# Key decay products of the HGRN2 level scan moved from the Vector engine to GpSimd

A Trainium2 kernel in raw Bass, reviewed for correctness before it was run.

## The reference

~~~python
import math
import jax, jax.numpy as jnp
from jax import lax
import numpy as np
D_MODEL = 1024
BATCH = 1
SEQ = 128
DEPTH = 2
DEC_BATCH = 1
DEC_SEQ = 256
PAST_LEN = 128
GRID_W = 64
N_EVEN = (DEPTH + 1) // 2
N_ODD = DEPTH // 2
D_A = D_MODEL // 2
D_B = D_MODEL - D_A
A_HEADS = 4
A_DK = D_A // A_HEADS
A_DV = D_A // A_HEADS
B_HEADS = 8
B_DH = D_B // B_HEADS
NA_ROWS = 8
NA_COLS = 16
CHUNK = 32
Q_BLOCK = 128
CONV_W = 3
D_FF = ((8 * D_MODEL // 3 + 127) // 128) * 128
N_MOD = 9
AB_IN = 5 * D_A + 3 * D_B
EPS = 1e-6
LB_MAX = 1.0 - 1e-4
kernel_name = "hybrid_hgrn2_natten_shortconv_diffusion_step"
def rmsnorm(x, g):
    xf = x.astype(jnp.float32)
    y = xf * lax.rsqrt(jnp.mean(xf * xf, axis=-1, keepdims=True) + EPS)
    return (y * g.astype(jnp.float32)).astype(x.dtype)
def adaln(cond, w, b):
    return (jax.nn.silu(cond) @ w + b)[:, None, :]
def mod_chunk(mod, i):
    return mod[..., i * D_MODEL:(i + 1) * D_MODEL]
def pre_norm(x, mod, j, g):
    return rmsnorm(x, g) * (1 + mod_chunk(mod, 3 * j + 1)) + mod_chunk(mod, 3 * j)
def post_residual(x, out, mod, j, g, w):
    return x + w * mod_chunk(mod, 3 * j + 2) * rmsnorm(out, g)
def swiglu(h, w_in, w_out):
    gate, up = jnp.split(h @ w_in, 2, axis=-1)
    return (jax.nn.silu(gate) * up) @ w_out
def hgrn2_lower_bounds(a_lb):
    p = jax.nn.softmax(a_lb.astype(jnp.float32), axis=0)
    return jnp.clip(jnp.cumsum(p, axis=0) - p[0], 0.0, LB_MAX)
def hgrn2_forget(z, lb):
    f = lb + (1.0 - lb) * jax.nn.sigmoid(z)
    log_f = jnp.maximum(jnp.log1p(-lb) + jax.nn.log_sigmoid(z), jnp.log(jnp.maximum(f, 1e-30)))
    k = (1.0 - lb) * jax.nn.sigmoid(-z)
    return log_f, k
def chunk_scan(q, k, v, log_f, s0):
    Bn, L, H, _ = q.shape
    n = L // CHUNK
    def chunks(t):
        return t.reshape(Bn, n, CHUNK, H, t.shape[-1]).transpose(1, 0, 3, 2, 4)
    causal = jnp.tril(jnp.ones((CHUNK, CHUNK), dtype=bool))[:, :, None]
    def step(S, blk):
        qc, kc, vc, gc = blk
        b = jnp.cumsum(gc, axis=2)
        diff = jnp.where(causal, b[:, :, :, None, :] - b[:, :, None, :, :], -jnp.inf)
        decay = jnp.exp(diff)
        att = jnp.einsum('bhtk,bhsk,bhtsk->bhts', qc, kc, decay)
        o = jnp.einsum('bhts,bhsv->bhtv', att, vc) + jnp.einsum('bhtk,bhkv->bhtv', qc * jnp.exp(b), S)
        b_end = b[:, :, -1:, :]
        S = (jnp.exp(b_end[:, :, 0, :])[..., None] * S
             + jnp.einsum('bhsk,bhsv->bhkv', kc * jnp.exp(b_end - b), vc))
        return S, o
    S, o = lax.scan(step, s0, (chunks(q), chunks(k), chunks(v), chunks(log_f)))
    return o.transpose(1, 0, 3, 2, 4).reshape(Bn, L, H, -1), S
def hgrn2_mixer(a_q, a_ffw, a_fbw, a_i, a_g, lb, gnorm, s0):
    Bn, L, _ = a_q.shape
    def heads(t):
        return t.astype(jnp.float32).reshape(Bn, L, A_HEADS, -1)
    q, v = heads(a_q), heads(a_i)
    logf_f, k_f = hgrn2_forget(heads(a_ffw), lb[0].reshape(A_HEADS, A_DK))
    logf_b, k_b = hgrn2_forget(heads(a_fbw), lb[1].reshape(A_HEADS, A_DK))
    o_f, s_f = chunk_scan(q, k_f, v, logf_f, s0[:, 0])
    def flip(t):
        return jnp.flip(t, axis=1)
    o_b, s_b = chunk_scan(flip(q), flip(k_b), flip(v), flip(logf_b), s0[:, 1])
    o = rmsnorm(o_f + flip(o_b), gnorm).reshape(Bn, L, D_A)
    o = o * jax.nn.silu(a_g.astype(jnp.float32))
    return o.astype(a_q.dtype), jnp.stack([s_f, s_b], axis=1)
def na_heads(t):
    Bn, L, _ = t.shape
    return t.reshape(Bn, L, B_HEADS, B_DH).transpose(0, 2, 1, 3)
def context_attention(q, k, v):
    Bn, H, L, dh = q.shape
    nb = L // Q_BLOCK
    scale = 1.0 / math.sqrt(dh)
    qb = q.reshape(Bn, H, nb, Q_BLOCK, dh).transpose(2, 0, 1, 3, 4)
    def blk(qi):
        s = jnp.einsum('bhqd,bhkd->bhqk', qi, k).astype(jnp.float32) * scale
        p = jax.nn.softmax(s, axis=-1).astype(v.dtype)
        return jnp.einsum('bhqk,bhkd->bhqd', p, v)
    o = lax.map(blk, qb)
    return o.transpose(1, 2, 0, 3, 4).reshape(Bn, H, L, dh)
def neighbourhood_attention(q, k, v, ck, cv, rpb):
    Bn, H, L, dh = q.shape
    rows = L // GRID_W
    wr = min(NA_ROWS, rows)
    scale = 1.0 / math.sqrt(dh)
    r = jnp.arange(rows)
    key_rows = jnp.clip(r - wr // 2, 0, rows - wr)[:, None] + jnp.arange(wr)[None, :]
    col = jnp.arange(GRID_W)
    c0 = jnp.clip(col - NA_COLS // 2, 0, GRID_W - NA_COLS)
    col_ok = (col[None, :] >= c0[:, None]) & (col[None, :] < c0[:, None] + NA_COLS)
    qg = q.reshape(Bn, H, rows, GRID_W, dh)
    kg = k.reshape(Bn, H, rows, GRID_W, dh)[:, :, key_rows]
    vg = v.reshape(Bn, H, rows, GRID_W, dh)[:, :, key_rows]
    s_loc = jnp.einsum('bhrqd,bhrjkd->bhrqjk', qg, kg).astype(jnp.float32) * scale
    r_idx = (key_rows - r[:, None] + NA_ROWS - 1)[:, None, :, None]
    c_idx = jnp.clip(col[None, :] - col[:, None], -(NA_COLS - 1), NA_COLS - 1) + NA_COLS - 1
    bias = rpb.astype(jnp.float32)[:, r_idx, c_idx[None, :, None, :]]
    s_loc = jnp.where(col_ok[:, None, :], s_loc + bias[None], -jnp.inf)
    s_loc = s_loc.reshape(Bn, H, rows, GRID_W, wr * GRID_W)
    s_ctx = jnp.einsum('bhrqd,bhcd->bhrqc', qg, ck).astype(jnp.float32) * scale
    p = jax.nn.softmax(jnp.concatenate([s_loc, s_ctx], axis=-1), axis=-1)
    p_loc = p[..., :wr * GRID_W].reshape(Bn, H, rows, GRID_W, wr, GRID_W).astype(v.dtype)
    p_ctx = p[..., wr * GRID_W:].astype(v.dtype)
    o = (jnp.einsum('bhrqjk,bhrjkd->bhrqd', p_loc, vg)
         + jnp.einsum('bhrqc,bhcd->bhrqd', p_ctx, cv))
    return o.reshape(Bn, H, L, dh)
def split_even(p):
    idx = [D_A, 2 * D_A, 3 * D_A, 4 * D_A, 5 * D_A, 5 * D_A + D_B, 5 * D_A + 2 * D_B]
    return jnp.split(p, idx, axis=-1)
def even_mixer_context(h, w_in, w_out, lb, gnorm):
    Bn, L, _ = h.shape
    a_q, a_ff, a_fb, a_i, a_g, b_q, b_k, b_v = split_even(h @ w_in)
    s0 = jnp.zeros((Bn, 2, A_HEADS, A_DK, A_DV), jnp.float32)
    o_a, s_fin = hgrn2_mixer(a_q, a_ff, a_fb, a_i, a_g, lb, gnorm, s0)
    q, k, v = na_heads(b_q), na_heads(b_k), na_heads(b_v)
    o_b = context_attention(q, k, v).transpose(0, 2, 1, 3).reshape(Bn, L, D_B)
    out = jnp.concatenate([o_a, o_b], axis=-1) @ w_out
    return out, s_fin, k, v
def even_mixer_latent(h, w_in, w_out, lb, gnorm, rpb, s_ctx, k_ctx, v_ctx):
    Bn, L, _ = h.shape
    a_q, a_ff, a_fb, a_i, a_g, b_q, b_k, b_v = split_even(h @ w_in)
    o_a, _ = hgrn2_mixer(a_q, a_ff, a_fb, a_i, a_g, lb, gnorm, s_ctx.astype(jnp.float32))
    o_b = neighbourhood_attention(na_heads(b_q), na_heads(b_k), na_heads(b_v), k_ctx, v_ctx, rpb)
    o_b = o_b.transpose(0, 2, 1, 3).reshape(Bn, L, D_B)
    return jnp.concatenate([o_a, o_b], axis=-1) @ w_out
def conv_mixer(h, w_in, conv_w, w_out):
    L = h.shape[1]
    b_gate, c_gate, xin = jnp.split(h @ w_in, 3, axis=-1)
    u = jnp.pad(c_gate * xin, ((0, 0), (CONV_W // 2, CONV_W // 2), (0, 0)))
    y = sum(conv_w[j] * u[:, j:j + L] for j in range(CONV_W))
    return (b_gate * y) @ w_out
def setup_inputs(seed: int = 0) -> dict:
    key = jax.random.key(seed)
    ks = jax.random.split(key, 24)
    D = D_MODEL
    def nrm(k, shape, s):
        return jax.random.normal(k, shape, jnp.float32) * s
    return {
        'x_prompt': nrm(ks[0], (BATCH, SEQ, D), 1.0),
        'x_sample': nrm(ks[1], (DEC_BATCH, DEC_SEQ, D), 1.0),
        'c': nrm(ks[2], (DEC_BATCH, D), 1.0),
        'state_hgrn': nrm(ks[3], (DEC_BATCH, N_EVEN, 2, A_HEADS, A_DK, A_DV), 0.5),
        'cache_k': nrm(ks[4], (DEC_BATCH, N_EVEN, B_HEADS, PAST_LEN, B_DH), 1.0),
        'cache_v': nrm(ks[5], (DEC_BATCH, N_EVEN, B_HEADS, PAST_LEN, B_DH), 1.0),
        'c_ctx': nrm(ks[6], (D,), 1.0),
        'mod_w': nrm(ks[7], (DEPTH, D, N_MOD * D), D ** -0.5),
        'mod_b': nrm(ks[8], (DEPTH, N_MOD * D), 0.02),
        'norm_pre': 1.0 + nrm(ks[9], (DEPTH, 3, D), 0.02),
        'norm_post': 1.0 + nrm(ks[10], (DEPTH, 3, D), 0.02),
        'ffn_w_in': nrm(ks[11], (DEPTH, 2, D, 2 * D_FF), D ** -0.5),
        'ffn_w_out': nrm(ks[12], (DEPTH, 2, D_FF, D), D_FF ** -0.5),
        'ab_w_in': nrm(ks[13], (N_EVEN, D, AB_IN), D ** -0.5),
        'ab_w_out': nrm(ks[14], (N_EVEN, D_A + D_B, D), (D_A + D_B) ** -0.5),
        'a_lb': nrm(ks[15], (N_EVEN, 2, D_A), 1.0),
        'a_gnorm': 1.0 + nrm(ks[16], (N_EVEN, A_DV), 0.02),
        'b_rpb': nrm(ks[17], (N_EVEN, B_HEADS, 2 * NA_ROWS - 1, 2 * NA_COLS - 1), 0.1),
        'cv_w_in': nrm(ks[18], (N_ODD, D, 3 * D), D ** -0.5),
        'cv_conv': nrm(ks[19], (N_ODD, CONV_W, D), CONV_W ** -0.5),
        'cv_w_out': nrm(ks[20], (N_ODD, D, D), D ** -0.5),
    }
def reference(x_prompt, x_sample, c, state_hgrn, cache_k, cache_v, c_ctx, mod_w, mod_b,
              norm_pre, norm_post, ffn_w_in, ffn_w_out, ab_w_in, ab_w_out, a_lb, a_gnorm,
              b_rpb, cv_w_in, cv_conv, cv_w_out):
    lb_all = hgrn2_lower_bounds(a_lb)
    xp, xs = x_prompt, x_sample
    new_s, new_k, new_v = [], [], []
    for l in range(DEPTH):
        mod_p = adaln(c_ctx[None, :], mod_w[l], mod_b[l])
        mod_s = adaln(c, mod_w[l], mod_b[l])
        xp = post_residual(xp, swiglu(pre_norm(xp, mod_p, 0, norm_pre[l, 0]), ffn_w_in[l, 0], ffn_w_out[l, 0]),
                           mod_p, 0, norm_post[l, 0], 0.5)
        xs = post_residual(xs, swiglu(pre_norm(xs, mod_s, 0, norm_pre[l, 0]), ffn_w_in[l, 0], ffn_w_out[l, 0]),
                           mod_s, 0, norm_post[l, 0], 0.5)
        hp = pre_norm(xp, mod_p, 1, norm_pre[l, 1])
        hs = pre_norm(xs, mod_s, 1, norm_pre[l, 1])
        j = l // 2
        if l % 2 == 0:
            op, s_fin, k_ctx, v_ctx = even_mixer_context(hp, ab_w_in[j], ab_w_out[j], lb_all[j], a_gnorm[j])
            new_s.append(s_fin)
            new_k.append(k_ctx)
            new_v.append(v_ctx)
            os_ = even_mixer_latent(hs, ab_w_in[j], ab_w_out[j], lb_all[j], a_gnorm[j], b_rpb[j],
                                    state_hgrn[:, j], cache_k[:, j], cache_v[:, j])
        else:
            op = conv_mixer(hp, cv_w_in[j], cv_conv[j], cv_w_out[j])
            os_ = conv_mixer(hs, cv_w_in[j], cv_conv[j], cv_w_out[j])
        xp = post_residual(xp, op, mod_p, 1, norm_post[l, 1], 1.0)
        xs = post_residual(xs, os_, mod_s, 1, norm_post[l, 1], 1.0)
        xp = post_residual(xp, swiglu(pre_norm(xp, mod_p, 2, norm_pre[l, 2]), ffn_w_in[l, 1], ffn_w_out[l, 1]),
                           mod_p, 2, norm_post[l, 2], 0.5)
        xs = post_residual(xs, swiglu(pre_norm(xs, mod_s, 2, norm_pre[l, 2]), ffn_w_in[l, 1], ffn_w_out[l, 1]),
                           mod_s, 2, norm_post[l, 2], 0.5)
    state_hgrn_new = jnp.stack(new_s, axis=1)
    cache_k_new = jnp.stack(new_k, axis=1)
    cache_v_new = jnp.stack(new_v, axis=1)
    return (xp, xs, state_hgrn_new, cache_k_new, cache_v_new)
_drawn_inputs = setup_inputs
def setup_inputs(seed=0):
    import zlib
    import numpy as np
    out = dict(_drawn_inputs(seed))
    spreads = {}
    factors = {'norm_post': 2.95, 'a_gnorm': 4.979, 'b_rpb': 5.025}
    for name, (base, spread) in spreads.items():
        noise = np.random.default_rng([zlib.crc32(name.encode()), seed]).standard_normal(out[name].shape)
        drawn = base * np.exp(spread * noise) if base else spread * noise
        out[name] = __import__('jax').numpy.asarray(drawn.astype(out[name].dtype))
    for name, factor in factors.items():
        out[name] = (out[name] * factor).astype(out[name].dtype)
    return out
~~~

## The kernel before

This version passed the check below.

Parts that the change does not touch are left out, as marked.

~~~python
from contextlib import ExitStack
import numpy as np
import concourse.bass as bass
from concourse import mybir
P = 128
D_MODEL, SEQ, DEC_SEQ, DEPTH = 1024, 128, 256, 2
NT = SEQ + DEC_SEQ
GROUPS = ((0, SEQ), (SEQ, NT))
KD = D_MODEL // P
D_FF = 2816
KF = D_FF // P
D_A = D_MODEL // 2
HEADS_A, HEADS_B, DH = 4, 8, 64
AB_IN = 8 * D_A
GRID_W, NA_COLS, NA_ROWS, ROWS = 64, 16, 8, DEC_SEQ // 64
RPB_W, RPB_H = 2 * NA_COLS - 1, 2 * NA_ROWS - 1
TOKS = NT // P
UNITS = HEADS_A * TOKS
EPS = 1e-6
LB_MAX = 1.0 - 1e-4
LEVELS = 7
PADDED = NT + 3
RING = 6
NEG = -1e30
# ... lines 25 to 27 left out
ALU = mybir.AluOpType
ACT = mybir.ActivationFunctionType
AX = mybir.AxisListType
PAR_MOD, PAR_PRE, PAR_POST, PAR_CONV, PAR_LB, PAR_GN, PAR_COND = 0, 144, 192, 240, 264, 272, 273
PAR_ROWS = 289
SUBLAYERS = (("ffn", 0), ("even", 0), ("ffn", 1), ("ffn", 2), ("odd", 0), ("ffn", 3))
HALF = (0.5, 1.0, 0.5, 0.5, 1.0, 0.5)
BETWEEN = ("modB", "modD", "modE", "modH", "modJ")
MOD_GROUPS = {"mod0": 2, "modA": 1, "modK": 1, "modL": 1, "modB": 1, "modC": 6, "modD": 1, "modE": 1, "modG": 1,
# ... lines 37 to 40 left out
MOD_BANK = [7, 6, 7, 3, 2, 6, 3, 3, 3, 3, 3, 3, 6, 6, 7, 6, 0, 6]
IN_SLOTS = {"ffn": 22, "even": 16, "odd": 12}
OUT_SLOTS = {"ffn": 12, "even": 4, "odd": 4}
def between(s):
    return first_group(BETWEEN[s - 1])
def constants():
    s = np.arange(P)[:, None]
    t = np.arange(P)[None, :]
    masks = np.zeros((P, LEVELS, P), np.int32)
    for lv in range(LEVELS):
        b = 1 << lv
        masks[:, lv] = (s // (2 * b) == t // (2 * b)) & (s // b != t // b)
# ... lines 53 to 92 left out
def trunk(nc, x_prompt, x_sample, c, state_hgrn, cache_k, cache_v, c_ctx, mod_w, mod_b, norm_pre, norm_post,
# ... lines 94 to 98 left out
    with ctx:
        def sb(name, shape, dt=F32):
            return ctx.enter_context(nc.sbuf_tensor(name, shape, dt))
        def sem(name):
            return ctx.enter_context(nc.semaphore(name))
        X = sb("X", [P, KD, NT])
        RAW = sb("RAW", [P, RING, 8, 256])
        WH = sb("WH", [P, 4, 8, P], F32R)
        WL = sb("WL", [P, 4, 8, P], F32R)
        TT = sb("TT", [P, 4, NT])
        SQ = sb("SQ", [P, 2, NT])
        with nc.sbuf_tensor("BELOW_KPL", [P, 512], F32):
            with nc.sbuf_tensor("KPL", [P, 4, P], F32R) as KPL:
                pass
        SUMS = sb("SUMS", [P, 3 * NT])
        ACC, ROOT, RSTD = (SUMS[:, i * NT:(i + 1) * NT] for i in range(3))
        IDENT = sb("IDENT", [P, P])
        ONES = sb("ONES", [P, P])
        LMASK = sb("LMASK", [P, LEVELS, P], I32)
        WINDOW = sb("WINDOW", [P, GRID_W])
        PAR = sb("PAR", [P, NT])
        COND = sb("COND", [P, KD, 32])
        ROWS = sb("ROWS", [P, 256])
        MOD = sb("MOD", [P, 144, 2])
        CA = sb("CA", [P, 6, KD, 2])
        CC = sb("CC", [P, 6, KD, 2])
        LBT = sb("LBT", [P, 4, 8])
        SMALL = sb("SMALL", [P, 3, 4])
        STAT = sb("STAT", [P, 8, TOKS])
        W7 = sb("W7", [P, 2, 2])
        EPSC = sb("EPSC", [P, 1])
        with nc.sbuf_tensor("OUTF", [P, KD, NT], F32) as OUTF:
            pass
        HH = sb("HH", [P, KD, NT], F32R)
        HL = sb("HL", [P, KD, NT], F32R)
        MIX_WORDS = 17152
        with nc.sbuf_tensor("AH", [P, KF, NT], F32R) as AH:
            with nc.sbuf_tensor("AL", [P, KF, NT], F32R) as AL:
                pass
        with ExitStack() as over_mix:
            def under(name, *shape):
                return over_mix.enter_context(nc.sbuf_tensor(name, [P, *shape], F32R))
            BQH, BKH = under("BQH", 4, NT), under("BKH", 4, NT)
            under("BELOW_KPH", 4 * NT + 384)
            KPH = under("KPH", 4, P)
            under("BELOW_BQL", 512 + 5 * 4 * NT)
            BQL, BKL = under("BQL", 4, NT), under("BKL", 4, NT)
        MIX = sb("MIX", [P, MIX_WORDS])
# ... lines 147 to 156 left out
        BQ, BK, BV = mix(0, 4, NT), mix(W15, 4, NT), mix(2 * W15, TOKS, 512)
        BIAS = [mix(3 * W15, 6, GRID_W), mix(AT0_BIAS, 6, GRID_W)]
        CV = mix(3 * W15 + 896, HEADS_B, DH)
        KP = SUMS[:, 0:512].rearrange("p (a b) -> p a b", a=4)
        AT0 = 3 * W15 + 1408
        QF, KFW, FF, FB, KBW, V, G = (mix(AT0 + i * W15, 4, NT) for i in range(7))
        VT = mix(AT0 + 5 * W15, TOKS, 512)
        CKR = TT[:, :, :].rearrange("p a b -> p (a b)")[:, 0:512]
        QB = BK
        ATT = mix(2 * W15, UNITS, P)
        ST = mix(3 * W15 + 384, 8, P)
        OUTM = mix(AT0 + 2 * W15, KD, NT)
        KS = G.rearrange("p h n -> p (h n)").rearrange("p (u t) -> p u t", u=UNITS)
        KJ = TT[:, :, :].rearrange("p a b -> p (a b)")
        KTOK = TT[:, :, :].rearrange("p a b -> p (a b)")[:, 0:1024].rearrange("p (h j t) -> p h j t", h=2, j=4)
        KOUT = SQ[:, :, :].rearrange("p a b -> p (a b)")[:, 0:512]
        CB, CG = mix(0, KD, PADDED), mix(KD * PADDED, KD, PADDED)
        U = mix(2 * KD * PADDED, 2, PADDED)
        Y = mix((2 * KD + 2) * PADDED, PADDED)
        OUTC = mix((2 * KD + 3) * PADDED + 1, KD, NT)
        XS = mix(0, TOKS, D_MODEL)
        XSQ = mix(TOKS * D_MODEL, TOKS, D_MODEL)
        PS = TT[:, 0:1, :].rearrange("p a (t n) -> p (a t) n", t=3)
        bank = [ctx.enter_context(nc.psum_tensor(f"bank{i}", [P, 512], F32)) for i in range(8)]
# ... lines 181 to 231 left out
        cat_hi, cat_ready = sem("cat_hi"), sem("cat_ready")
        sig_done, prep, ks_done, qb_done, q_gated, k_joined = (
            sem(n) for n in ("sig_done", "prep", "ks_done", "qb_done", "q_gated", "k_joined"))
        diag_mm, diag_out = sem("diag_mm"), sem("diag_out")
        lvl_mm, lvl_out, lvl_q, lvl_k, lvl_t = (sem(n) for n in ("lvl_mm", "lvl_out", "lvl_q", "lvl_k", "lvl_t"))
        state_landed, state_stored = sem("state_landed"), sem("state_stored")
        k_turned, k_copied, st_mm, st_ready = sem("k_turned"), sem("k_copied"), sem("st_mm"), sem("st_ready")
# ... lines 239 to 262 left out
        AB_ORDER = [10, 11, 12, 13, 14, 15, 2, 3, 4, 5, 0, 1, 6, 7, 8, 9]
# ... lines 264 to 307 left out
        def pe_half(e, st, jj, xh, xl, nk, out, first, last, i=0):
            H = 2 * stages[st]["m"] + jj
# ... lines 310 to 316 left out
        def pe_four(e, st, outs, order, high_ready, ready, tail):
            H = 2 * stages[st]["m"]
# ... lines 319 to 349 left out
        def ab_bank(tau):
            return bank[tau % 4 if tau < 12 else tau % 3 if tau < 24 else 4 + tau % 4]
        def two_halves(t, other, at, blocks, b, left=0, right=None):
            a, z = t.rearrange("p h n -> p (h n)"), other.rearrange("p h n -> p (h n)")
            step = z.offset - a.offset + (b if right is None else right) - left
            return bass.AP(tensor=a.tensor, offset=a.offset + at + left, ap=[a.ap[0], [2 * b, blocks], [step, 2], [1, b]])
        def two_totals(t, other, at, blocks, b, left, right, n):
            a, z = t.rearrange("p h n -> p (h n)"), other.rearrange("p h n -> p (h n)")
            step = z.offset - a.offset + right - left
# ... lines 359 to 383 left out
                    f, m = SUBLAYERS[int(st[-1])][1], stages[st]["m"]
                    w = ffn_w_in[f // 2, f % 2].rearrange("(k p) n -> p k n", p=P)
                    with sp.Fori(0, 2) as i:
                        for j in range(8, 14):
                            sp.wait_ge(half_ready, i * 12 + 2 * (m + j - RING + 1))
                            col = i * 768 + ((j // 2) * 256 + (j % 2) * D_FF)
                            load(st, j, w[:, :, bass.ds(col, 256)], 8)
        @block.gpsimd
        def _(pool):
            pool.memset(ONES[:], 1.0)
            pool.memset(COND[:], 0.0)
            pool.memset(W7[:], 1.0)
            pool.memset(EPSC[:], EPS).then_inc(const_set, 1)
            def first_splits(st):
                pool.wait_ge(half_ready, 2 * stages[st]["m"])
                for n in range(2):
                    for half in split_dve(pool, st, n, 8):
                        half()
            def half_low(st):
                pool.wait_ge(half_ready, 2 * stages[st]["m"] + 3)
                split_dve(pool, st, 1, 8)[1]()
            first_splits("in0")
            pool.dma_start(LMASK[:], level_masks).then_inc(masks_landed, 16)
            pool.dma_start(WINDOW[:], window_mask).then_inc(masks_landed, 16)
            half_low("in1")
            pool.wait_ge(masks_landed, 16 * 2)
            pool.wait_ge(h_ready, 16)
            pool.dma_start(CKR, cache_k[0, 0].rearrange("h t d -> t h d")).then_inc(ctx_landed, 16)
            pool.dma_start(CV, cache_v[0, 0].rearrange("h t d -> t h d")).then_inc(ctx_landed, 16)
            def bias_load(h):
                for j in range(2):
                    off = h * RPB_H * RPB_W + (5 - j) * RPB_W + NA_COLS - 1 - (GRID_W - 1)
                    pool.dma_start(BIAS[h % 2][64 * j:64 * j + 64], bass.AP(
                        tensor=b_rpb.tensor, offset=b_rpb.offset + off,
                        ap=[[1, GRID_W], [RPB_W, 6], [1, GRID_W]])).then_inc(bias_landed[h % 2], 16)
            bias_load(0)
            bias_load(1)
            for h in range(HEADS_B):
                pool.wait_ge(bias_landed[h % 2], 32 * (h // 2 + 1))
                pool.tensor_tensor(BIAS[h % 2], BIAS[h % 2], WINDOW[:].rearrange("p (a b) -> p a b", a=1)
                                   .broadcast_to([P, 6, GRID_W]), ALU.add).then_inc(bias_ready, 1)
                if 1 <= h < HEADS_B - 1:
                    pool.wait_ge(s_biased, 2 * h)
                    bias_load(h + 1)
            pool.wait_ge(pv_done, 24)
            pool.dma_start(ST, state_hgrn[0, 0].rearrange("w h k v -> k (w h) v")).then_inc(state_landed, 16)
            pool.wait_ge(lvl_q, 3 * LEVELS)
            first_splits("out1")
            for s in range(2, 6):
                half_low(f"in{s}")
        @block.scalar
        def _(act):
            act.dma_start(IDENT[:], identity).then_inc(setup_landed, 16)
            rows = [(PAR_MOD, mod_b.rearrange("l (t p) -> (l t) p", p=P)),
                    (PAR_PRE, norm_pre.rearrange("l j (t p) -> (l j t) p", p=P)),
                    (PAR_POST, norm_post.rearrange("l j (t p) -> (l j t) p", p=P)),
                    (PAR_CONV, cv_conv.rearrange("o w (t p) -> (o w t) p", p=P)),
                    (PAR_LB, a_lb.rearrange("o w (t p) -> (o w t) p", p=P)),
                    (PAR_GN, a_gnorm),
                    (PAR_COND, c_ctx.rearrange("(t p) -> t p", p=P)),
                    (PAR_COND + 8, c[0].rearrange("(t p) -> t p", p=P))]
            n_par = 0
            for r0, src in rows:
                done, n = 0, src.shape[0]
                while done < n:
                    tile, at = divmod(r0 + done, P)
                    k = min(n - done, P - at)
                    act.dma_start(PS[at:at + k, tile, :], src[done:done + k, :]).then_inc(setup_landed, 16)
                    done += k
                    n_par += 1
            assert n_par == 10, n_par
            xr = [x_prompt[0], x_sample[0, 0:P], x_sample[0, P:2 * P]]
            for t in range(TOKS):
                act.dma_start(XS[:, t, :], xr[t]).then_inc(x_landed, 16)
            act.wait_ge(par_ready, 1)
            act.wait_ge(const_set, 1)
            act.activation(COND[:, :, 0:2], PAR[:, PAR_COND:PAR_COND + 16].rearrange("p (g k) -> p k g", g=2),
                           ACT.Silu).then_inc(cond_ready, 1)
            act.wait_ge(lb_step, 1)
            act.activation(LBT[:, 0, :], LBT[:, 1, :], ACT.Exp).then_inc(lb_step, 1)
            def mod_rows_out(g):
                B = bank[MOD_BANK[g]]
                act.wait_ge(mod_used, 4 * g + 4)
                if g >= 1:
                    act.wait_ge(mod_turned, g)
                act.activation(ROWS[:], B[:, 0:256], ACT.Copy).then_inc(mod_rows, 1)
            def mod_cols_out(g):
                B = bank[MOD_BANK[g]]
                act.wait_ge(mod_turned, g + 1)
                act.activation(MOD[:, 8 * g:8 * g + 8, :].rearrange("p t g -> p (t g)"), B[:, 0:16],
                               ACT.Copy).then_inc(mod_cols, 1)
            def root(src, at, when):
                act.wait_ge(*when)
# ... lines 477 to 494 left out
            def tile_squares(s, st, n, b, d):
                act.wait_ge(half_used, used(st, n, b))
                B = bank[4 + d % 4]
# ... lines 498 to 568 left out
            def even(s):
                def proj(tau):
# ... lines 571 to 586 left out
                    B = ab_bank(tau)
# ... lines 588 to 599 left out
                    if part == 6:
# ... lines 601 to 603 left out
                        return
                    act.activation({0: QF, 1: FF, 2: FB}[part][:, q, :], cols3(B), ACT.Copy).then_inc(proj_out, 1)
                def gate_sigmoids(w):
                    z, k = (FF, FB)[w], (KFW, KBW)[w]
                    act.wait_ge(proj_out, 16 + 4 * w)
                    act.activation(k, z, ACT.Sigmoid, scale=-1.0).then_inc(sig_done, 1)
# ... lines 610 to 619 left out
                    if tau == 9:
                        act.wait_ge(kout_turned, 1)
                        act.activation(KOUT, bank[7][:], ACT.Copy).then_inc(kout_ready, 1)
                        act.wait_ge(kout_ready, 1)
                        act.dma_start(cache_k_new[0, 0].rearrange("h t d -> t h d"),
                                      KOUT.rearrange("p (h d) -> p h d", h=HEADS_B)).then_inc(k_stored, 16)
                act.wait_ge(proj_out, 12)
                act.dma_start(cache_v_new[0, 0].rearrange("h t d -> t h d"),
                              BV[:, 0, :].rearrange("p (h d) -> p h d", h=HEADS_B)).then_inc(v_stored, 16)
                g0 = first_group("modC")
                for step in range(24 + 3):
                    u = step
                    if u < 24:
                        act.wait_ge(s_max, 2 * u + 2)
                        if u >= 4:
                            act.wait_ge(p_turned, u - 3)
                        n = P if u % 3 == 0 else NT
                        act.activation(TT[:, u % 4, 0:n], bank[4 + u % 2][:, 0:n], ACT.Exp,
                                       bias=SMALL[:, 0, u % 4:u % 4 + 1], scale=DH ** -0.5,
                                       accum_out=SMALL[:, 1, u % 4:u % 4 + 1]).then_inc(s_exp, 1)
                    if step % 4 == 1 and step > 1:
                        mod_cols_out(g0 + step // 4 - 1)
                    u = step - 2
                    if 0 <= u < 24:
                        n = P if u % 3 == 0 else NT
                        act.wait_ge(p_turned, u + 1)
                        if u == 0:
                            act.wait_ge(k_stored, 16)
                        if u >= 2:
                            act.wait_ge(pv_done, u - 1)
                        act.activation(SQ[:, u % 2, 0:n], bank[6][:, 0:n], ACT.Copy).then_inc(p_copied, 1)
                    u = step - 3
                    if 0 <= u < 24 and u % 6 == 5:
                        act.wait_ge(pv_done, u + 1)
                        act.activation(BQ[:, u // 6, 0:SEQ], bank[7][:, 0:SEQ], ACT.Copy)
                        act.activation(in_rows(BQ[:, u // 6, :]), mirrored(bank[7]), ACT.Copy).then_inc(ob_done, 1)
                    if step % 4 == 0 and step > 0:
                        mod_rows_out(g0 + step // 4 - 1)
                    if step < 24 and step % 2 == 0:
                        proj(12 + step // 2)
                    if step in (7, 15):
                        gate_sigmoids(step // 8)
                def join(lv):
                    b = 1 << lv
                    for j in range(3):
                        if lv:
                            act.wait_ge(lvl_k, 3 * (lv - 1) + j + 1)
                        act.activation(KJ[:, 512 * j:512 * j + 512].rearrange("p (m w i) -> p m w i", w=2, i=b),
                                       two_halves(KFW, KBW, 512 * j, 256 // b, b), ACT.Copy).then_inc(k_joined, 1)
                act.wait_ge(prep, 18)
                for lv in range(LEVELS):
                    join(lv)
                    proj(24 + lv)
                proj(31)
                for ht in range(4):
                    act.activation(HH[:, 4 + ht, :], BQ[:, ht, :], ACT.Copy).then_inc(cat_hi, 1)
                for h in range(HEADS_A):
                    act.wait_ge(k_turned, h + 1)
                    if h >= 2:
                        act.wait_ge(st_mm, h - 1)
                    act.activation(KTOK[:, h % 2].rearrange("p j t -> p (j t)"), bank[5][:],
                                   ACT.Copy).then_inc(k_copied, 1)
                def head_root(h):
                    act.wait_ge(o_stat, h + 1)
                    if h >= 1:
                        act.wait_ge(o_step, 3 * (h - 1) + 1)
                    act.activation(ROOT[:], cols3(bank[h]), ACT.Sqrt, bias=EPSC[:, 0:1],
                                   scale=1.0 / P).then_inc(o_root, 1)
                for h in range(HEADS_A):
                    act.wait_ge(st_ready, 4 * h + 4)
                    if h == 0:
                        act.wait_ge(st_ready, 4 * HEADS_A)
                        for w in range(2):
                            act.dma_start(state_new[0, 0, w].rearrange("h k v -> k h v"),
                                          (KFW, KBW)[w][:, :, 0:P]).then_inc(state_stored, 16)
                    act.wait_ge(o_mm, h + 1)
                    if h >= 2:
                        act.wait_ge(o_stat, h - 1)
                    act.activation(SQ[:, h % 2, :], cols3(bank[h]), ACT.Square).then_inc(o_sq, 1)
                    act.activation(FF[:, h, :], cols3(bank[h]), ACT.Copy).then_inc(o_copied, 1)
                    if h == 1:
                        head_root(0)
                for h in range(1, HEADS_A + 1):
                    if h < HEADS_A:
                        head_root(h)
                    if h >= 1:
                        act.wait_ge(o_step, 3 * h)
                        act.activation(HH[:, h - 1, :], FF[:, h - 1, :], ACT.Copy).then_inc(cat_hi, 1)
                act.wait_ge(state_stored, 32)
                for n in range(3):
                    for b in range(2):
                        ahead(act, split_act, s, "out", n)[b]()
                        out_tile(s, OUTM, f"out{s}", n, b, 2 * n + b)
# ... lines 713 to 769 left out
        def _(dve):
# ... lines 771 to 935 left out
            def even(s):
# ... lines 937 to 943 left out
                def proj_low(tau):
                    part, q = divmod(AB_ORDER[tau // 2] * 2 + tau % 2, 4)
                    B = bank[tau % 4]
# ... lines 947 to 980 left out
                for step in range(24 + 1):
# ... lines 982 to 1007 left out
                    if step in (9, 17):
                        w = step // 8 - 1
                        dve.wait_ge(sig_done, 2 * w + 2)
                        gate((FF, FB)[w], w)
                    if step in (10, 18):
                        gate((KFW, KBW)[step // 8 - 1], step // 8 - 1, k=True)
                    if step in (11, 19):
                        clamp((FF, FB)[step // 8 - 1])
                    if step % 4 == 2 and 6 <= step < 26:
                        coefficients(g0 + step // 4 - 1)
                assert ticks[0] == 18, ticks
                dve.wait_ge(prep, 18)
                dve.wait_ge(s_mm, 24)
                flat = lambda t, j: t.rearrange("p h n -> p (h n)")[:, 512 * j:512 * j + 512]
                for j in range(3):
                    dve.tensor_tensor(flat(G, j), flat(KFW, j), flat(KBW, j), ALU.add).then_inc(ks_done, 1)
                dve.wait_ge(proj_out, 24)
                for j in range(3):
                    dve.tensor_tensor(flat(QB, j), flat(QF, j), flat(FB, j), ALU.mult).then_inc(qb_done, 1)
                dve.wait_ge(pv_done, 24)
                dve.wait_ge(v_stored, 16)
                for j in range(3):
                    dve.wait_ge(diag_mm, j + 1)
                    dve.tensor_copy(ATT[:, 4 * j:4 * j + 4, :].rearrange("p u t -> p (u t)"),
                                    bank[j][:]).then_inc(diag_out, 1)
                    dve.wait_ge(qb_done, j + 1)
                    dve.tensor_tensor(flat(QF, j), flat(QF, j), flat(FF, j), ALU.mult).then_inc(q_gated, 1)
                coefficients(g0 + 5)
                def cat_lo(ht):
                    dve.wait_ge(cat_hi, ht + 1)
                    dve.tensor_tensor(HL[:, 4 + ht, :], BQ[:, ht, :], HH[:, 4 + ht, :].bitcast(F32),
                                      ALU.subtract).then_inc(cat_ready, 1)
                def totals(lv, j):
                    b = 1 << lv
                    dve.wait_ge(lvl_k, 3 * lv + j + 1)
                    dve.wait_ge(lvl_q, 3 * lv + j + 1)
                    left, right = (two_totals(FF, FB, 512 * j, 256 // b, b, at, at, 1) for at in (0, b))
                    dve.tensor_tensor(left, left, right, ALU.mult).then_inc(lvl_t, 1)
                for lv in range(LEVELS):
                    b = 1 << lv
                    for j in range(3):
                        dve.wait_ge(lvl_mm, 3 * lv + j + 1)
                        if lv == 0:
                            dve.wait_ge(diag_out, j + 1)
                        else:
                            dve.wait_ge(lvl_out, 3 * (lv - 1) + j + 1)
                            dve.wait_ge(lvl_t, 3 * (lv - 1) + j + 1)
                        mask = LMASK[:, lv:lv + 1, :].broadcast_to([P, 4, P])
                        dve.copy_predicated(ATT[:, 4 * j:4 * j + 4, :], mask,
                                            bank[j][:].rearrange("p (u t) -> p u t", u=4)).then_inc(lvl_out, 1)
                        if lv == 0:
                            dve.wait_ge(q_gated, j + 1)
                        k = two_halves(KFW, KBW, 512 * j, 256 // b, b)
                        dve.tensor_tensor(k, k, two_totals(FF, FB, 512 * j, 256 // b, b, b, 0, b),
                                          ALU.mult).then_inc(lvl_k, 1)
                        q = two_halves(QB, QF, 512 * j, 256 // b, b)
                        dve.tensor_tensor(q, q, two_totals(FB, FF, 512 * j, 256 // b, b, b, 0, b),
                                          ALU.mult).then_inc(lvl_q, 1)
                        if j:
                            totals(lv, j - 1)
                    if 1 <= lv <= 4:
                        split_dve(dve, f"in{s}", 14 + (lv - 1) // 2, 8)[(lv - 1) % 2]()
                    totals(lv, 2)
                for ht in range(4):
                    cat_lo(ht)
                dve.wait_ge(state_landed, 16)
                dve.wait_ge(lvl_t, 3 * LEVELS)
                for h in range(HEADS_A):
                    dve.wait_ge(st_mm, h + 1)
                    B = bank[3 + h % 2]
                    for w in range(2):
                        k, f = (KFW, KBW)[w], (FF, FB)[w]
                        unit = 1 + w
                        dve.tensor_copy(k[:, h, 0:P], B[:, 256 * w:256 * w + P]).then_inc(st_ready, 1)
                        dve.scalar_tensor_tensor(k[:, h, P:2 * P], ST[:, 4 * w + h, :], f[:, h, unit * P:unit * P + 1],
                                                 B[:, 256 * w + P:256 * w + 256], ALU.mult, ALU.add) \
                            .then_inc(st_ready, 1)
                def head_lo(h):
                    dve.wait_ge(cat_hi, 4 + h + 1)
                    dve.tensor_tensor(HL[:, h, :], FF[:, h, :], HH[:, h, :].bitcast(F32),
                                      ALU.subtract).then_inc(cat_ready, 1)
                dve.wait_ge(proj_out, 32)
                for h in range(HEADS_A):
                    dve.wait_ge(o_root, h + 1)
                    dve.reciprocal(RSTD[:], ROOT[:]).then_inc(o_step, 1)
                    if h:
                        head_lo(h - 1)
                    dve.wait_ge(o_step, 3 * h + 1)
                    dve.tensor_tensor(FF[:, h, :], FF[:, h, :], RSTD[:], ALU.mult).then_inc(o_step, 1)
                    dve.wait_ge(o_step, 3 * h + 2)
                    dve.scalar_tensor_tensor(FF[:, h, :], FF[:, h, :], PAR[:, PAR_GN:PAR_GN + 1], G[:, h, :],
                                             ALU.mult, ALU.mult).then_inc(o_step, 1)
                head_lo(HEADS_A - 1)
                dve.wait_ge(half_ready, 2 * stages[f"out{s}"]["m"] + 4)
                for n_ in range(3):
                    for b in range(2):
                        ahead(dve, split_dve, s, "out", n_)[b]()
                        add_terms(s, 2 * n_ + b, OUTM)
                turnover(s, OUTM, 3)
            def odd(s):
                for t in (CB, CG, U):
# ... lines 1109 to 1187 left out
        def _(pe):
# ... lines 1189 to 1213 left out
            def mod_turn(g):
                pick = IDENT[:].rearrange("p (q r) -> p q r", r=32)[:, :, 0:2]
                B = bank[MOD_BANK[g]]
# ... lines 1217 to 1331 left out
            def even(s):
                def proj(tau):
# ... lines 1334 to 1348 left out
                    H = 2 * (stages[f"in{s}"]["m"] + j)
# ... lines 1350 to 1380 left out
                for step in range(24 + 3):
                    u = step
                    if u < 24:
                        h, i = divmod(u, 3)
                        ht, pb = h // 2, DH * (h % 2)
                        S = bank[4 + u % 2]
# ... lines 1387 to 1415 left out
                            pe.matmul(bank[7][pb:pb + DH, 0:P], BV[:, 0, h * DH:(h + 1) * DH], SQ[:, u % 2, 0:P],
                                      start=True, stop=True).then_inc(pv_done, 1)
                        else:
                            first = (u - 1) % 2
                            for t, v in enumerate((BV[:, 1, h * DH:(h + 1) * DH], BV[:, 2, h * DH:(h + 1) * DH],
                                                   CV[:, h, :])):
                                two = SQ[:, 0:2, t * P:(t + 1) * P]
                                out = bank[7][pb:pb + DH, P:NT].rearrange("p (a b) -> p a b", a=2)
                                mm = pe.matmul(out if first == 0 else out[:, ::-1, :], v, two, start=(t == 0),
                                               stop=(t == 2))
                            mm.then_inc(pv_done, 2)
                    if step < 24 and step % 2 == 0:
                        proj(12 + step // 2)
                    elif step < 24:
                        if step == 1:
                            pe.wait_ge(proj_out, 12)
                        mod_pair("modC", 2 * (step // 2))
                    if step % 4 == 0 and step > 0:
                        mod_turn(g0 + step // 4 - 1)
                def unit(t, u):
                    return t[:, u // TOKS, (u % TOKS) * P:(u % TOKS + 1) * P]
                pe.wait_ge(proj_out, 24)
                for j in range(3):
                    pe.wait_ge(ks_done, j + 1)
                    for u in range(4 * j, 4 * j + 4):
                        mm = pe.matmul(bank[j][:, (u % 4) * P:(u % 4 + 1) * P], KS[:, u, :], unit(QF, u),
                                       start=True, stop=True)
                    mm.then_inc(diag_mm, 1)
                proj(24)
                for lv in range(LEVELS):
                    b = 1 << lv
                    for j in range(3):
                        if lv == 0:
                            pe.wait_ge(diag_out, j + 1)
                            pe.wait_ge(q_gated, j + 1)
                        else:
                            pe.wait_ge(lvl_out, 3 * (lv - 1) + j + 1)
                            pe.wait_ge(lvl_q, 3 * (lv - 1) + j + 1)
                        pe.wait_ge(k_joined, 3 * lv + j + 1)
                        for u in range(4 * j, 4 * j + 4):
                            mm = pe.matmul(bank[j][:, (u % 4) * P:(u % 4 + 1) * P],
                                           KJ[:, P * u:P * u + P],
                                           two_halves(QB, QF, P * u, 64 // b, b), start=True, stop=True)
                        mm.then_inc(lvl_mm, 1)
                    proj(25 + lv)
                pe.wait_ge(proj_out, 32)
                pe.wait_ge(lvl_q, 3 * LEVELS)
                for h in range(HEADS_A + 1):
                    if h < HEADS_A:
                        if h >= 1:
                            pe.wait_ge(k_copied, h)
                        for j, (k, blk) in enumerate(((KFW, 0), (KFW, 1), (KBW, 0), (KBW, 2))):
                            mm = pe.transpose(bank[5][:, j * P:(j + 1) * P], k[:, h, blk * P:(blk + 1) * P], IDENT[:])
                        mm.then_inc(k_turned, 1)
                    g = h - 1
                    if g >= 0:
                        pe.wait_ge(k_copied, g + 1)
                        if g >= 2:
                            pe.wait_ge(st_ready, 4 * (g - 1))
                        for j, blk in enumerate((0, 1, 0, 2)):
                            mm = pe.matmul(bank[3 + g % 2][:, j * P:(j + 1) * P], KTOK[:, g % 2, j, :],
                                           VT[:, blk, g * P:(g + 1) * P], start=True, stop=True)
                        mm.then_inc(st_mm, 1)
                pe.wait_ge(mod_cols, first_group("modD"))
                def head_stat(h):
                    pe.wait_ge(o_copied, h + 1)
                    pe.matmul(cols3(bank[h]), ONES[:], SQ[:, h % 2, :], start=True, stop=True).then_inc(o_stat, 1)
                for h in range(HEADS_A):
                    pe.wait_ge(st_ready, 4 * h + 4)
                    O = bank[h]
                    for t in range(TOKS):
                        out = O[:, t * P:(t + 1) * P]
                        terms = [(VT[:, t, h * P:(h + 1) * P], ATT[:, TOKS * h + t, :])]
                        if t > 0:
                            first = (ST[:, h, :], KFW[:, h, P:2 * P])
                            last = (ST[:, 4 + h, :], KBW[:, h, P:2 * P])
                            terms.append((first[t - 1], QF[:, h, t * P:(t + 1) * P]))
                            terms.append((last[2 - t], QB[:, h, t * P:(t + 1) * P]))
                        for n, (l, r) in enumerate(terms):
                            mm = pe.matmul(out, l, r, start=(n == 0), stop=(n == len(terms) - 1))
                    mm.then_inc(o_mm, 1)
                    if h >= 1:
                        head_stat(h - 1)
                def cat_wait(kk):
                    pe.wait_ge(cat_ready, kk - 4 + 1 if kk >= 4 else 4 + kk + 1)
                steps = out_four(s, (4, 5, 6, 7, 0, 1, 2, 3), cat_wait)
                next(steps)
                head_stat(HEADS_A - 1)
                for _ in steps:
                    pass
                out_small(s)
                turnover(s)
            def odd(s):
# ... lines 1509 to 1554 left out
_INS = ['x_prompt', 'x_sample', 'c', 'state_hgrn', 'cache_k', 'cache_v', 'c_ctx', 'mod_w', 'mod_b', 'norm_pre',
        'norm_post', 'ffn_w_in', 'ffn_w_out', 'ab_w_in', 'ab_w_out', 'a_lb', 'a_gnorm', 'b_rpb', 'cv_w_in',
        'cv_conv', 'cv_w_out']
_OUTS = [(1, 128, 1024), (1, 256, 1024), (1, 1, 2, 4, 128, 128), (1, 1, 8, 128, 64), (1, 1, 8, 128, 64)]
def kernel(**inputs):
# ... lines 1560 to 1565 left out
    for name, a in given.items():
        arrays[f"in_{name}"] = a
        args.append(nc.dram_tensor(f"in_{name}", a.shape, mybir.dt.from_np(a.dtype), kind="ExternalInput").ap())
    for i, shape in enumerate(_OUTS):
        args.append(nc.dram_tensor(f"out_{i}", shape, F32, kind="ExternalOutput").ap())
# ... lines 1571 to 1574 left out
~~~

## The change

In the seven-level scan of the even sublayer, the Vector engine masks the level's scores, scales keys, scales queries and folds the decay totals. The change gives the key scaling to GpSimd, which is otherwise idle after loading the recurrent state, so that it runs beside the Vector engine's masking and query scaling. GpSimd starts a block once the keys have been copied into `KJ` and the previous level's totals are final. The join on ScalarE and the state transposes on TensorE get waits that name their producers directly.

~~~diff
--- before.py
+++ after.py
@@ -426,8 +426,20 @@
                     pool.wait_ge(s_biased, 2 * h)
                     bias_load(h + 1)
             pool.wait_ge(pv_done, 24)
             pool.dma_start(ST, state_hgrn[0, 0].rearrange("w h k v -> k (w h) v")).then_inc(state_landed, 16)
+            for lv in range(LEVELS):
+                b = 1 << lv
+                for j in range(3):
+                    pool.wait_ge(k_joined, 3 * lv + j + 1)
+                    if lv:
+                        pool.wait_ge(lvl_t, 3 * (lv - 1) + j + 1)
+                    else:
+                        pool.wait_ge(ks_done, j + 1)
+                        pool.wait_ge(q_gated, j + 1)
+                    k = two_halves(KFW, KBW, 512 * j, 256 // b, b)
+                    pool.tensor_tensor(k, k, two_totals(FF, FB, 512 * j, 256 // b, b, b, 0, b),
+                                       ALU.mult).then_inc(lvl_k, 1)
             pool.wait_ge(lvl_q, 3 * LEVELS)
             first_splits("out1")
             for s in range(2, 6):
                 half_low(f"in{s}")
@@ -662,8 +674,9 @@
                 def join(lv):
                     b = 1 << lv
                     for j in range(3):
                         if lv:
+                            act.wait_ge(lvl_mm, 3 * (lv - 1) + j + 1)
                             act.wait_ge(lvl_k, 3 * (lv - 1) + j + 1)
                         act.activation(KJ[:, 512 * j:512 * j + 512].rearrange("p (m w i) -> p m w i", w=2, i=b),
                                        two_halves(KFW, KBW, 512 * j, 256 // b, b), ACT.Copy).then_inc(k_joined, 1)
                 act.wait_ge(prep, 18)
@@ -1056,11 +1069,8 @@
                         dve.copy_predicated(ATT[:, 4 * j:4 * j + 4, :], mask,
                                             bank[j][:].rearrange("p (u t) -> p u t", u=4)).then_inc(lvl_out, 1)
                         if lv == 0:
                             dve.wait_ge(q_gated, j + 1)
-                        k = two_halves(KFW, KBW, 512 * j, 256 // b, b)
-                        dve.tensor_tensor(k, k, two_totals(FF, FB, 512 * j, 256 // b, b, b, 0, b),
-                                          ALU.mult).then_inc(lvl_k, 1)
                         q = two_halves(QB, QF, 512 * j, 256 // b, b)
                         dve.tensor_tensor(q, q, two_totals(FB, FF, 512 * j, 256 // b, b, b, 0, b),
                                           ALU.mult).then_inc(lvl_q, 1)
                         if j:
@@ -1458,8 +1468,9 @@
                                            two_halves(QB, QF, P * u, 64 // b, b), start=True, stop=True)
                         mm.then_inc(lvl_mm, 1)
                     proj(25 + lv)
                 pe.wait_ge(proj_out, 32)
+                pe.wait_ge(lvl_k, 3 * LEVELS)
                 pe.wait_ge(lvl_q, 3 * LEVELS)
                 for h in range(HEADS_A + 1):
                     if h < HEADS_A:
                         if h >= 1:
~~~

## The check

The check is the build for the chip, then a run in the instruction-level simulator with its race detector on. The run must end, and the outputs must be finite and agree with the reference within bounds. The ways it can end:

A. it passes
B. a data race: two accesses to the same memory (SBUF, PSUM or DRAM) that nothing orders, a PSUM bank conflict among them
C. a semaphore race: a wait that different increments can meet, or an increment or clear that is not ordered with a wait and can change what the wait sees
D. deadlock or hang: instructions wait on each other for ever, whether the build finds the cycle, the simulator stops, or the run times out
E. NaN or inf turns up in an output or on the way
F. wrong values: finite, but they differ from the reference by more than the check allows
G. a read of memory that was never written or still holds another tile's data, or an access out of bounds
H. the build refuses the kernel: no space, an operand or instruction that the hardware rules do not allow, or a check of the builder such as low-precision accumulation
I. the chip stops the program with an error

## The review, before the run

The main risk is ordering that used to come free from the Vector engine doing keys and queries in one queue. Each such implication must now have its own wait.

**KFW/KBW, level writes.** GpSimd scales block j in place.
- The join's read of the same halves is closed by `pool.wait_ge(k_joined, 3 * lv + j + 1)`.
- The Vector engine's sum into `G` is closed at level 0 by `ks_done, j + 1`. `flat(..., j)` and `two_halves(..., 512 * j, ...)` cover the same 512 columns.
- Gates and sigmoids come earlier: ScalarE waits `prep, 18` before `join(0)`, and GpSimd inherits that through `k_joined`.
- GpSimd's own previous level is ordered by the round trip `lvl_k` → join → `k_joined`, so consecutive GpSimd instructions need no implicit barrier.

**KJ reuse.** The old `lvl_k` implied that the matmul had finished, because the Vector engine had waited on `lvl_mm`. GpSimd does not wait on it. The new `act.wait_ge(lvl_mm, 3 * (lv - 1) + j + 1)` restores the write-after-read order. `lvl_k` still orders the join's read of the scaled keys. The later `KTOK` overwrite of the same bytes follows `k_turned`, behind all level matmuls on TensorE.

**FF/FB totals.** At level lv GpSimd reads FF at 2bm+b and FB at 2bm. `totals(lv, j)` writes FF and FB at 2bm.
- Write after read: `totals` waits `lvl_k, 3 * lv + j + 1`, now GpSimd's increment.
- Read after write: GpSimd waits `lvl_t, 3 * (lv - 1) + j + 1`. The increments arrive in (lv, j) order, because `totals(lv, 0)` and `totals(lv, 1)` run inside the j loop and `totals(lv, 2)` after it.
- Later overwrites of FF wait on `st_ready`, which is behind `lvl_t, 3 * LEVELS` and hence behind every GpSimd read.

**Queries.** The products on `QB` and `QF` remain on the Vector engine. Their `lvl_mm`, `lvl_t` and level-0 `q_gated` waits still stand.

**After the levels.** `lvl_q` no longer implies finished keys. TensorE now waits `lvl_k, 3 * LEVELS` before transposing `KFW` and `KBW`. The Vector engine's state writes there wait on `st_mm`, which is later still.

**Counts.** `lvl_k` gets 7 × 3 = 21 increments, all from GpSimd; the old Vector increment is removed. `k_joined` and `lvl_t` each get 21 from one engine. The last waits ask for 21. No wait can be met by a different producer.

**Deadlock.** GpSimd reaches the loop after `pv_done, 24`, which the Vector engine also needs before the level scan. `totals(lv, j)` now needs GpSimd, which needs `k_joined(lv, j)`. `lvl_mm(lv, j)` already required that join, so this is no new cycle. The join's `lvl_mm` wait was previously implied by `lvl_k`. The projections of tiles 14 and 15 (`proj(28)` to `proj(31)`, issued after levels 3 to 6) use Vector splits made after the j loops of levels 1 to 4. Those sit behind the `lvl_mm` waits and `totals(lv, 1)` of their own level, two levels before the projection that uses them, so they still arrive. `first_splits("out1")` already waited for all of `lvl_q`.

**Instruction legality.** The patterns are unchanged, with three free dimensions and a fixed jump of 4608+b for the keys and 1536-b for the totals. GpSimd already runs fp32 `tensor_tensor` in place with a broadcast in the bias loop. All operands are in SBUF. The Trainium skill's "GPSIMD Engine Reference" forbids PSUM operands there, and none appear.

**Numerics and initialisation.** The fp32 products use the same operands in the same order. Nothing new is read before it is written.

**Shared port.** Contention between the Vector engine and GpSimd, described in the Trainium skill's "SBUF — State Buffer", costs time only.

The least trusted place is the lost implication from `lvl_k` to `lvl_mm` at the join. It is closed by the added wait with the right index. What remains is some consumer in the omitted lines that leaned on `lvl_q` for keys; every visible consumer is covered.

Chances: A 0.91, B 0.04, C 0.01, D 0.015, E 0.005, F 0.01, G 0.003, H 0.005, I 0.002.

Forecast: A

## The result

The version passed the check. It also gave the right result on a Trainium2 chip.

## An earlier try

An earlier version of this change failed with a data race:

~~~text
RaceCondition: Single-core race (core 0)
WRITE(MIX) without proper synchronization with prior op READ(MIX) which is DVE instruction #419, but this WRITE is only synchronized with DVE instructions through #418.
Prior Instruction I-4129 : DVE TensorTensor wait:S[s_mm]>=24 out=[dt.float32@MIX_set+15232:[[17152, 128], [1, 512]]] in=[dt.float32@MIX_set+7552:[[17152, 128], [1, 512]], dt.float32@MIX_set+12160:[[17152, 128], [1, 512]]] op=AluOpType.add  update:S[ks_done]++1
Current Instruction I-739 :  PL TensorTensor wait:S[k_joined]>=1 out=[dt.float32@MIX_set+7552:[[17152, 128], [2, 256], [4609, 2]]] in=[dt.float32@MIX_set+7552:[[17152, 128], [2, 256], [4609, 2]], dt.float32@MIX_set+9089:[[17152, 128], [2, 256], [1535, 2]]] op=AluOpType.mult  update:S[lvl_k]++1
~~~

From that version to this one:

~~~diff
--- before.py
+++ after.py
@@ -427,18 +427,21 @@
                     bias_load(h + 1)
             pool.wait_ge(pv_done, 24)
             pool.dma_start(ST, state_hgrn[0, 0].rearrange("w h k v -> k (w h) v")).then_inc(state_landed, 16)
             for lv in range(LEVELS):
                 b = 1 << lv
                 for j in range(3):
                     pool.wait_ge(k_joined, 3 * lv + j + 1)
                     if lv:
                         pool.wait_ge(lvl_t, 3 * (lv - 1) + j + 1)
+                    else:
+                        pool.wait_ge(ks_done, j + 1)
+                        pool.wait_ge(q_gated, j + 1)
                     k = two_halves(KFW, KBW, 512 * j, 256 // b, b)
                     pool.tensor_tensor(k, k, two_totals(FF, FB, 512 * j, 256 // b, b, b, 0, b),
                                        ALU.mult).then_inc(lvl_k, 1)
             pool.wait_ge(lvl_q, 3 * LEVELS)
             first_splits("out1")
             for s in range(2, 6):
                 half_low(f"in{s}")
         @block.scalar
         def _(act):
@@ -666,18 +669,19 @@
                         mod_rows_out(g0 + step // 4 - 1)
                     if step < 24 and step % 2 == 0:
                         proj(12 + step // 2)
                     if step in (7, 15):
                         gate_sigmoids(step // 8)
                 def join(lv):
                     b = 1 << lv
                     for j in range(3):
                         if lv:
+                            act.wait_ge(lvl_mm, 3 * (lv - 1) + j + 1)
                             act.wait_ge(lvl_k, 3 * (lv - 1) + j + 1)
                         act.activation(KJ[:, 512 * j:512 * j + 512].rearrange("p (m w i) -> p m w i", w=2, i=b),
                                        two_halves(KFW, KBW, 512 * j, 256 // b, b), ACT.Copy).then_inc(k_joined, 1)
                 act.wait_ge(prep, 18)
                 for lv in range(LEVELS):
                     join(lv)
                     proj(24 + lv)
                 proj(31)
                 for ht in range(4):
@@ -1459,18 +1463,19 @@
                             pe.wait_ge(lvl_q, 3 * (lv - 1) + j + 1)
                         pe.wait_ge(k_joined, 3 * lv + j + 1)
                         for u in range(4 * j, 4 * j + 4):
                             mm = pe.matmul(bank[j][:, (u % 4) * P:(u % 4 + 1) * P],
                                            KJ[:, P * u:P * u + P],
                                            two_halves(QB, QF, P * u, 64 // b, b), start=True, stop=True)
                         mm.then_inc(lvl_mm, 1)
                     proj(25 + lv)
                 pe.wait_ge(proj_out, 32)
+                pe.wait_ge(lvl_k, 3 * LEVELS)
                 pe.wait_ge(lvl_q, 3 * LEVELS)
                 for h in range(HEADS_A + 1):
                     if h < HEADS_A:
                         if h >= 1:
                             pe.wait_ge(k_copied, h)
                         for j, (k, blk) in enumerate(((KFW, 0), (KFW, 1), (KBW, 0), (KBW, 2))):
                             mm = pe.transpose(bank[5][:, j * P:(j + 1) * P], k[:, h, blk * P:(blk + 1) * P], IDENT[:])
                         mm.then_inc(k_turned, 1)
                     g = h - 1
~~~

## Which parts matter

Each of these was run through the same check:

- the change without its part at lines 430 to 430 (from `pool.wait_ge(lvl_q, 3 * LEVELS)`) of the kernel before: deadlocked ("DeadlockException: Deadlock detected! / simulate(): machine quiescent with 22 timeline(s) still parked — deadlock: /   core 0 I-1533: parked on SemWait { wait: SyncWait { sync_type: semaphore, id: 183, ant_name: Some("lvl_k"), wait_mode: sem_ge_imm, wait_value: Some(1), wait_reg: None }, receive_overhead_ns: 8 }")
- the change without its part at lines 666 to 666 (from `act.wait_ge(lvl_k, 3 * (lv - 1) + j + 1)`) of the kernel before: failed with a data race ("RaceCondition: Single-core race (core 0) / READ(TT) without proper synchronization with prior op WRITE(TT) which is Activation instruction #374, but this READ is only synchronized with Activation instructions through #371. / Prior Instruction I-1598 : ACT Activation wait:S[lvl_k]>=1 out=[dt.float32@TT_set:[[1536, 128], [1, 512]]] in=[dt.float32@MIX_set+7552:[[17152, 128], [4, 128], [4610, 2], [1, 2]], 0, 1, 0] func=ActivationFunctionType.Copy  update:S[k_joined]++1")
- the change without its part at lines 1060 to 1062 (from `k = two_halves(KFW, KBW, 512 * j, 256 // b, b)`) of the kernel before: failed with a data race ("RaceCondition: Single-core race (core 0) / READ(MIX) without proper synchronization with prior op WRITE(MIX) which is Pool instruction #44, but this READ is only synchronized with Pool instructions through #42. / Prior Instruction I-741 :  PL TensorTensor wait:S[q_gated]>=1 out=[dt.float32@MIX_set+7552:[[17152, 128], [2, 256], [4609, 2]]] in=[dt.float32@MIX_set+7552:[[17152, 128], [2, 256], [4609, 2]], dt.float32@MIX_set+9089:[[17152, 128], [2, 256], [1535, 2]]] op=AluOpType.mult  update:S[lvl_k]++1")

## Why

The change splits work that one in-order queue used to do. The orders that queue gave for free had to be written out, and the runs shown decide several of them.

**Level-0 keys against the sum into `G`.** The Vector engine reads `KFW` and `KBW` in `dve.tensor_tensor(flat(G, j), flat(KFW, j), flat(KBW, j), ALU.add)`, and GpSimd now overwrites those halves. The earlier try's GpSimd loop had only the `k_joined` wait at level 0 and raced there. Its message pairs the add into MIX+15232, which is `G` (AT0 = 6016, plus 6 × 1536), with the Pool multiply at MIX+7552, which is `KFW`. ScalarE's copy says nothing about the Vector engine's read. This version adds `pool.wait_ge(ks_done, j + 1)` and `pool.wait_ge(q_gated, j + 1)`. The `q_gated` increments follow all three sums in the Vector queue, and no printed line shows GpSimd needing them for another reason. Which of the two waits would be enough alone was not run.

**Reuse of `KJ`.** Before, `lvl_k` came from the Vector engine after its wait on `lvl_mm`, so it also meant that the matmul had read the block. GpSimd never waits on `lvl_mm`, so `lvl_k` lost that meaning. The run without `act.wait_ge(lvl_mm, 3 * (lv - 1) + j + 1)` raced on TT. The write named there has key step 4610 = 4608 + 2, hence b = 2, and waits `lvl_k` >= 1: level 1, block 0. The reader is not printed; by the code it is TensorE's matmul on `KJ`.

**One producer of `lvl_k`.** With the Vector engine's multiply left in beside GpSimd's, the run raced on MIX. Without the GpSimd loop, the run deadlocked. In code order the holder would have been that loop's `.then_inc(lvl_k, 1)`. The waiter that the message names is parked on `lvl_k` >= 1, the value that both `join(1)` at block 0 and the Vector engine's `totals(0, 0)` ask for; the message does not name the engine. With the old increment removed, nothing else supplies it. In the full version GpSimd gives 7 × 3 = 21.

**Totals.** `totals` overwrites FB at the left starts, which GpSimd reads. `dve.wait_ge(lvl_k, 3 * lv + j + 1)` orders that overwrite after the read. In the other direction `pool.wait_ge(lvl_t, 3 * (lv - 1) + j + 1)` makes the next level see the folded product. Dropping either was not run; by the code each would leave a race on FF or FB.

**State transposes.** `lvl_q` at 21 does not imply `lvl_k` at 21. When the Vector engine issues the last query product, the latest `lvl_k` it has waited for is 19, in `totals(6, 0)`. Blocks 1 and 2 of the last level could still be open. Head 1 starts at flat column 384 and runs past 512 into block 1, so its transposes could meet an unfinished multiply. `pe.wait_ge(lvl_k, 3 * LEVELS)` closes this. A run without only that line was not run.

**GpSimd after GpSimd.** Each level's write goes through `lvl_k`, the join and `k_joined` before GpSimd touches the block again, so its own next level is ordered by semaphores.

**Numbers.** The fp32 products use the same operands in the same order of levels. The pass confirms the values.

The evidence does not settle which single waits inside the GpSimd loop are necessary, nor whether the kernel became faster.

## On a chip

The right result on a Trainium2 chip is reported, so values on the chip are not in doubt for that run; speed is not shown. By the Trainium skill's "SBUF — State Buffer", a Vector instruction with two SBUF inputs and a GpSimd instruction that reads SBUF take an exclusive lock on the shared port, so the two engines may serialise where the change wants overlap.

## The review in hindsight

The forecast of A was right. The step that decided it was asking what each old semaphore had implied besides its name: "GpSimd does not wait on it. The new `act.wait_ge(lvl_mm, 3 * (lv - 1) + j + 1)` restores the write-after-read order." The run without that line raced on TT, as this reasoning predicts.

It also closed the level-0 read of the keys by `ks_done`, the very conflict on which the earlier try failed, and it saw that `lvl_q` no longer covers finished keys for the transposes. The single-producer count of 21 agrees with the deadlock when the GpSimd loop is missing.

One small gap: the review never says what the `q_gated` wait on GpSimd is for. It follows the three sums in the Vector queue and so overlaps with `ks_done`. This does not touch the verdict.

## What to carry to other kernels

When an operation moves to another engine, list what its semaphore used to imply through the old queue's order, not only the event it names. Here `lvl_k` had also meant that the matmul was done, and the run without an explicit wait for that raced. List as well every read by the old engine that the moved write used to follow; the earlier try raced on one of them. Remove the old producer in the same step, since keeping both raced and leaving the new one out deadlocked.
